# A change to a kernel

A Trainium2 kernel in raw Bass. Each change is traced through the code before it is run; then its result is given, and at the end why.

## The inputs

From the reference program:

~~~python
D_MODEL = 1024
BATCH = 1
SEQ = 1024
DEPTH = 1
DEC_BATCH = 8
DEC_SEQ = 8
PAST_LEN = 8192
PAGE_SIZE = 128
MIX_WIDTH = D_MODEL
C_CONV = MIX_WIDTH // 2
C_RWKV = MIX_WIDTH - C_CONV
HEAD_DIM = 64
N_HEADS = C_RWKV // HEAD_DIM
CONV_WIDTH = 31
D_DECAY_LORA = 64
D_AAA_LORA = 64
D_GATE_LORA = 128
D_SHIFT = 3 * C_RWKV + D_DECAY_LORA + D_AAA_LORA + D_GATE_LORA
D_IN = 2 * C_CONV + D_SHIFT
N_EXPERT_GROUPS = 4
EXPERTS_PER_GROUP = 8
TOP_K = 2
D_EXPERT = 256
RMS_EPS = 1e-6
LN_EPS = 1e-5
GN_EPS = 64e-5
RWKV_SPLITS = (C_RWKV, 2 * C_RWKV, 3 * C_RWKV, 3 * C_RWKV + D_DECAY_LORA,
               3 * C_RWKV + D_DECAY_LORA + D_AAA_LORA)
kernel_name = "hymba_conformer_rwkv7_hiermoe_step"
~~~

The reference program's inputs, by name, type and shape:

~~~text
x_prompt: float32 [1, 1024, 1024]
x_sample: float32 [8, 8, 1024]
state_conv: float32 [1, 8, 30, 512]
state_shift: float32 [1, 8, 1792]
state_wkv: float32 [1, 8, 8, 64, 64]
norm1_g: float32 [1, 1024]
w_in: float32 [1, 1024, 2816]
conv_w: float32 [1, 31, 512]
conv_b: float32 [1, 512]
conv_ln_g: float32 [1, 512]
conv_ln_b: float32 [1, 512]
mu_shift: float32 [1, 1792]
w0: float32 [1, 512]
w_decay_up: float32 [1, 64, 512]
a0: float32 [1, 512]
w_aaa_up: float32 [1, 64, 512]
w_gate_up: float32 [1, 128, 512]
k_k: float32 [1, 512]
k_a: float32 [1, 512]
r_k: float32 [1, 512]
gn_g: float32 [1, 512]
gn_b: float32 [1, 512]
w_out: float32 [1, 1024, 1024]
norm2_g: float32 [1, 1024]
w_router_group: float32 [1, 1024, 4]
b_router_group: float32 [1, 4]
w_router_expert: float32 [1, 1024, 32]
b_router_expert: float32 [1, 32]
w_exp_gate: float32 [1, 4, 8, 1024, 256]
w_exp_up: float32 [1, 4, 8, 1024, 256]
w_exp_down: float32 [1, 4, 8, 256, 1024]
norm_f_g: float32 [1024]
~~~

## The kernel

This version passes the check below. Parts that the changes do not touch are left out, as marked.

~~~python
from contextlib import ExitStack
import numpy as np
import concourse.bass as bass
from concourse import mybir
F32 = mybir.dt.float32
U32 = mybir.dt.uint32
ALU = mybir.AluOpType
ACT = mybir.ActivationFunctionType
AX = mybir.AxisListType
P = 128
D = 1024
DC = D // P
SEQ = 1024
SB, ST = 8, 8
NS = SB * ST
N = SEQ + NS
NT = SEQ // P + 1
C = 512
CT = C // P
# ... lines 20 to 38 left out
LV = 6
LV8 = 3
# ... lines 41 to 51 left out
def hybrid_decoder_step(nc, x_prompt, x_sample, state_conv, state_shift, state_wkv, norm1_g, w_in, conv_w, conv_b,
# ... lines 53 to 57 left out
    with ctx:
        def sb(name, shape, dt=F32):
            return ctx.enter_context(nc.sbuf_tensor(name, shape, dt))
        def sem(name):
            return ctx.enter_context(nc.semaphore(name))
        xn2_rows = nc.dram_tensor("xn2_rows", (N, D), F32, kind="Internal").ap()
        y_rows = nc.dram_tensor("y_rows", (N * TOPK, D), F32, kind="Internal").ap()
        ident = sb("ident", [P, P])
# ... lines 66 to 69 left out
        mask_lv = sb("mask_lv", [P, LV, 64])
        mask_lv0t = sb("mask_lv0t", [P, 64])
# ... lines 72 to 78 left out
        before = sb("before", [P, P])
# ... lines 80 to 92 left out
        def at(off, *shape):
            n = int(np.prod(shape))
            assert off + n <= ARENA, (off, n)
            v = arena[:, off:off + n]
            if len(shape) > 1:
                names = "abcdef"[:len(shape)]
                v = v.rearrange(f"p ({' '.join(names)}) -> p {' '.join(names)}",
                                **{k: s for k, s in zip(names[1:], shape[1:])})
            return v
        O_ZS = 0
        O_XN = O_ZS + ZT * N
# ... lines 104 to 109 left out
        zs = at(O_ZS, ZT, N)
        squares = at(O_ZS, D)
# ... lines 112 to 125 left out
        ps = ctx.enter_context(nc.psum_tensor("ps", [P, 8, 512], F32))
# ... lines 127 to 137 left out
        R0, K0, V0, WA0, GL0 = 0, 4, 8, 12, 13
        conv_sq = ksq
        conv_rstd = iclr[0]
        conv_sig = iclr[1]
        off = [O_HX]
        def take(*shape):
            v = at(off[0], *shape)
            off[0] += int(np.prod(shape))
            return v
        lwst = take(C)
        vst = take(CT, P)
        e_in = [take(CT, P), at(O_EX + CT * 64, CT, P)]
        e_ex, e_neg = take(CT, P), take(CT, P)
        AR = [take(CT, 2, P), at(O_EX + CT * 64 + CT * P, CT, 2, P)]
        bt, kt = take(CT, P), take(CT, P)
# ... lines 153 to 159 stand in the diff
        GK = take(2, CT, 2, 64)
# ... lines 161 to 168 stand in the diff
        s_stage = at(O_EX + CT * 64 + SB * 64, SB * P)
# ... lines 170 to 176 stand in the diff
        wout = at(O_XN, DC, D)
        xres = [at(O_HX + s * D, D) for s in range(3)]
        hres = at(O_ZS, NT, D)
        off[0] = O_ZS + NT * D
        xn2 = [take(D) for _ in range(2)]
        x2T = [take(DC, P) for _ in range(2)]
        squares2 = take(D)
        assert off[0] <= O_XN
        def pieces(ap3, ap2, hp):
            return ((ap3[:, 0:NT - 1, hp, :], ap2[:, 0:SEQ].rearrange("p (i n) -> p i n", n=P)),
                    (ap3[:, NT - 1, hp, 0:NS], ap2[:, SEQ:N]))
        w_rt = w_da[:, 0:DC * (NG + NE)].rearrange("p (c n) -> p c n", c=DC)
        b_rt = w0_all[:, 0:NG + NE]
        lg = at(O_EX, NT, NG + NE)
        O_RT = O_ZS + NT * D + 2 * D
# ... lines 192 to 230 left out
        off[0] = O_ZS + NT * D
# ... lines 232 to 243 left out
        def banks(b, n=1):
            return ps[:, b:b + n, :].rearrange("p b n -> p (b n)")
# ... lines 246 to 260 left out
        tail_psum, tail_copied = sem("tail_psum"), sem("tail_copied")
        tanh_done = sem("tanh_done")
        decay_psum, decay_sum, decay_done = sem("decay_psum"), sem("decay_sum"), sem("decay_done")
        kkr_done, iclr_psum, iclr_done, ksq_done = sem("kkr_done"), sem("iclr_psum"), sem("iclr_done"), sem("ksq_done")
        knorm_part, knorm_root, knorm_done = sem("knorm_part"), sem("knorm_root"), sem("knorm_done")
        kprep_done, kback_psum, kk_done = sem("kprep_done"), sem("kback_psum"), sem("kk_done")
        tails_out = sem("tails_out")
        cmean_psum, cdev_done, csq_done, cvar_part = (sem(n) for n in ("cmean_psum", "cdev_done", "csq_done",
                                                                       "cvar_part"))
        cvar_done, cstd_done, csig_done, cnorm_done = (sem(n) for n in (
            "cvar_done", "cstd_done", "csig_done", "cnorm_done"))
        co_done = sem("co_done")
        c_in, c_psum, e_done, prod_done = sem("c_in"), sem("c_psum"), sem("e_done"), sem("prod_done")
        prod2_done = sem("prod2_done")
# ... lines 275 to 282 stand in the diff
        def rwkv_turns(engine, turn):
            with engine.Fori(0, (NT - 1) // 2 - 1) as t:
                for q in range(2):
                    turn(2 * t + q, q, P)
            turn(NT - 3, 0, P)
            turn(NT - 2, 1, NS)
        fin_psum, fin_copied, fin_stored = sem("fin_psum"), sem("fin_copied"), sem("fin_stored")
        s_loaded, s8_psum, s8_in = sem("s_loaded"), sem("s8_psum"), sem("s8_in")
        a8_done, uv8_done, s8_done = sem("a8_done"), sem("uv8_done"), sem("s8_done")
        gmean_psum, gdev_done, gsq_done, gvar_part = (sem(n) for n in ("gmean_psum", "gdev_done", "gsq_done",
                                                                       "gvar_part"))
        gvar_done, gstd_done, grstd_done = sem("gvar_done"), sem("gstd_done"), sem("grstd_done")
        gback_psum, gback_used, rk_done, rk_psum, rk_used = (sem(n) for n in ("gback_psum", "gback_used", "rk_done",
                                                                              "rk_psum", "rk_used"))
# ... lines 297 to 331 left out
        def _(sp):
            def load_x(i):
                if i >= 3:
                    sp.wait_ge(xn_done, i - 2)
                src = x_prompt[0, i * P:(i + 1) * P, :] if i < NT - 1 else x_sample.rearrange("b t d -> (b t) d")
                sp.dma_start(x_in[i % 3][0:rows_of(i), :], src).then_inc(x_loaded[i % 3], 16)
# ... lines 338 to 397 left out
            for i in range(NT):
# ... lines 399 to 401 left out
                src = x_prompt[0, i * P:(i + 1) * P, :] if i < NT - 1 else x_sample.rearrange("b t d -> (b t) d")
                sp.dma_start(xres[i % 3][0:r, :], src).then_inc(x_loaded[i % 3], 16)
# ... lines 404 to 412 left out
            def load_expert(e, s):
                for part, (w, m) in enumerate(((w_exp_gate, DC), (w_exp_up, DC), (w_exp_down, 2))):
                    src = w[0].rearrange("g e (p c) n -> (g e) p (c n)", c=m)
                    sp.dma_start(wx[s][:, part * DC * F:(part + 1) * DC * F],
                                 src[bass.ds(e, 1), :, :].rearrange("a p n -> (a p) n"))\
# ... lines 418 to 434 left out
            def result_out(i):
                r = rows_of(i)
                sp.wait_ge(fin_done, i + 1)
                dst = y_prompt[0, i * P:(i + 1) * P, :] if i < NT - 1 else y_sample.rearrange("b t d -> (b t) d")
                sp.dma_start(dst, fin[i % 2][0:r, :]).then_inc(fin_out[i % 2], 16)
# ... lines 440 to 454 left out
        def _(pool):
# ... lines 456 to 463 left out
            link(pool.memset(ident[:, :], 0.0))
            select(ident[:, :], ALU.not_equal, 0, 1, [[-1, P]], 1.0)
# ... lines 466 to 483 left out
            link(pool.memset(mask_lv[0:64, :, :], 1.0))
            for k in range(LV):
                m = 1 << k
                blocks = [[0, 32 // m], [0, 2 * m]]
                v = mask_lv[0:64, k, :]
# ... lines 489 to 492 left out
            link(pool.memset(mask_lv0t[0:64, :], 1.0))
            select(mask_lv0t[0:64, :], ALU.is_ge, 0, 1, [[-2, 32], [0, 2]])
            select(mask_lv0t[0:64, :], ALU.is_ge, 0, -1, [[2, 32], [0, 2]])
            select(mask_lv0t[0:64, :], ALU.is_ge, -1, 0, [[0, 32], [1, 2]])
            select(mask_lv0t[0:64, :], ALU.not_equal, 0, 1, [[-1, 64]], 1.0)
# ... lines 498 to 511 left out
            link(pool.memset(head_back[:, :, :], 0.0))
            for hp in range(CT):
                select(head_back[:, hp, :], ALU.not_equal, 2 * hp, -1, [[1, 2], [0, 64]], 1.0)
            link(pool.memset(chmean[:, :], 1.0 / C))
            link(pool.memset(ones[:, :], 1.0))
            link(pool.memset(before[:, :], 1.0))
            pool.affine_select(out=before[:, :], in_=before[:, :], compare_op=ALU.is_ge, fill=0.0, base=-1,
                               pattern=[[1, P]], channel_multiplier=-1).then_inc(const_ready, 1)
            for j in range(ZT):
                q = NCONV + j
                zt = ORDER[q] - 8
                pool.wait_ge(z_ready, j + 1)
                pool.tensor_copy(lastz[:, zt, 0:1], zbuf[j % 2][:, SEQ:SEQ + 1])
                pool.tensor_copy(lastz[:, zt, 1:1 + SB], zbuf[j % 2][:, 1 + SEQ:].rearrange(
                    "p (b t) -> p b t", b=SB)[:, :, ST]).then_inc(last_done, 1)
# ... lines 527 to 532 stand in the diff
                    pool.wait_ge(c_psum, i)
                pool.tensor_copy(lwst[0:r, :].rearrange("p (a n) -> p a n", a=1), sgw[0:r, bass.ds(i, 1), :])
                if not first:
                    pool.wait_ge(tok_psum, 3 * i - 2)
                pool.tensor_copy(vst[:, :, 0:r], zs[:, V0:V0 + CT, bass.ds(i * P, r)]).then_inc(c_in, 1)
            def scaled_r_k(i, q, r, first=False):
                pool.wait_ge(e_done, i + 1)
                if not first:
                    pool.wait_ge(gk_psum, 2 * i)
                pool.tensor_tensor(AR[q][:, :, 1, 0:r], zs[:, R0:R0 + CT, bass.ds(i * P, r)], e_in[q][:, :, 0:r],
                                   ALU.mult)
                pool.tensor_tensor(kt[:, :, 0:r], zs[:, K0:K0 + CT, bass.ds(i * P, r)], e_neg[:, :, 0:r], ALU.mult)\
# ... lines 545 to 552 stand in the diff
                for c in range(2):
                    x1t(2 * i + c, c)
                scaled_r_k(i + 1, 1 - q, next_r)
            stage_in(0, P, first=True)
            scaled_r_k(0, 0, P, first=True)
            rwkv_turns(pool, pool_turn)
            x1t(2 * (NT - 1), 0)
            pool.wait_ge(fin_psum, CT + 1)
            for v, pattern, base, cm in ((r_desc, [[-1, EG]], EG, 0), (r_thr, [[P, EG]], P, 0), (r_iote, [[1, NE]], 0, 0),
                                         (r_iots, [[1, P]], 0, 0), (r_iotc, [[1, NCOL]], 0, 0),
                                         (r_val[:, 0, :, :], [[TOPK * P, NT], [1, TOPK]], 1, TOPK),
                                         (r_val[:, 1, :, :], [[P, NT], [0, TOPK]], 1, 1)):
                ins = pool.iota(v, pattern=pattern, base=base, channel_multiplier=cm,
                                allow_small_or_imprecise_dtypes=True)
            ins.then_inc(iota_done, 1)
# ... lines 568 to 601 left out
        def _(act):
# ... lines 603 to 611 left out
            def copy_T(i):
                act.wait_ge(xT_psum, i + 1)
                r = rows_of(i)
                act.activation(xnT[:, 0:4, i * P:i * P + r],
                               banks(2 * (i % 2)).rearrange("p (c n) -> p c n", c=4)[:, :, 0:r], ACT.Copy)\
# ... lines 617 to 626 left out
            for q, t in enumerate(ORDER):
                pr = banks(3 * (q % 2), 3)
                act.wait_ge(proj_done, q + 1)
                if q < NCONV:
# ... lines 631 to 637 left out
                    continue
# ... lines 639 to 643 left out
                act.activation(zb[:, 1:1 + SEQ], pr[:, 0:SEQ], ACT.Copy)
                act.activation(zb[:, 1 + SEQ:].rearrange("p (b t) -> p b t", b=SB)[:, :, 1:],
                               pr[:, SEQ:N].rearrange("p (b t) -> p b t", b=SB), ACT.Copy)
                act.activation(zb[:, 1 + SEQ:].rearrange("p (b t) -> p b t", b=SB)[:, :, 0],
                               shift0[:, t - 8, :], ACT.Copy)
                act.activation(zb[:, 0:1], stat[:, 7, 0:1], ACT.Copy).then_inc(z_ready, 1)
            act.wait_ge(zs_done, ZT)
            act.activation(zs[0:64, WA0, :], zs[0:64, WA0, :], ACT.Tanh)
            act.activation(zs[:, GL0, :], zs[:, GL0, :], ACT.Sigmoid).then_inc(tanh_done, 1)
            for h in range(2):
                act.wait_ge(tail_psum, h + 1)
                act.activation(shift_tail[0:1 + SB, h * 7 * P:(h + 1) * 7 * P], banks(6, 2)[0:1 + SB, 0:7 * P],
                               ACT.Copy).then_inc(tail_copied, 1)
            for j, rows in enumerate([HB] + [(b1 - b0) * SK for b0, b1 in TG]):
                act.wait_ge(tail_psum, 3 + j)
                act.activation(conv_tail[0:rows, j, :], banks((6, 7, 6, 7)[j])[0:rows, :], ACT.Copy)\
# ... lines 660 to 692 left out
            def exps(i, q, r, part):
                if r == P:
                    cum = ps[:, 0:2, :].rearrange("p b (h e n) -> p (b h) e n", h=2, e=2)
                else:
                    cum = banks(0).rearrange("p (h e n) -> p h e n", h=CT, e=2)
                if part == 0:
                    act.wait_ge(c_psum, i + 1)
                    act.activation(e_in[q][:, :, 0:r], cum[:, :, 0, :], ACT.Exp)
                elif part == 1:
                    act.activation(e_neg[:, :, 0:r], cum[:, :, 0, :], ACT.Exp, scale=-1.0)
                else:
                    act.activation(e_ex[:, :, 0:r], cum[:, :, 1, :], ACT.Exp).then_inc(e_done, 1)
            def tok_copies(i, r):
                for j, (dst, b) in enumerate(((vtok, 0), (btok, 1), (ktok, 0))):
                    act.wait_ge(tok_psum, 3 * i + j + 1)
# ... lines 708 to 720 stand in the diff
                    .then_inc(rhs_done, 1)
            def y_copy(i, n, c):
                act.wait_ge(y_psum, n + 1)
                act.activation(yT[:, bass.ds(i, 1), :, c * 64:c * 64 + 64].rearrange("p a h n -> p (a h) n"),
                               banks(4)[:, 0:CT * 64].rearrange("p (h n) -> p h n", h=CT), ACT.Copy)\
                    .then_inc(y_done, 1)
            act.wait_ge(co_done, CT)
# ... lines 728 to 736 stand in the diff
                    rhs_copy(2 * i + c)
                    y_copy(i, 2 * i + c, c)
            for part in range(3):
                exps(0, 0, P, part)
            rwkv_turns(act, act_turn)
            def final_copy(n, width):
                act.wait_ge(fin_psum, n + 1)
                if n:
                    act.wait_ge(fin_stored, 32 * n)
                act.activation(s_stage[0:64, 0:width], banks(0, 2)[0:64, 0:width], ACT.Copy).then_inc(fin_copied, 1)
# ... lines 747 to 754 stand in the diff
                    act.wait_ge(fin_psum, hp + 1)
                act.activation(S8, banks(7).rearrange("p (b n) -> p b n", b=SB), ACT.Copy).then_inc(s8_in, 1)
                act.wait_ge(rhs_psum, n8 + hp + 1)
                act.activation(RHS[:, hp, :], banks(2)[:, 0:64], ACT.Copy).then_inc(rhs_done, 1)
                act.wait_ge(y_psum, n8 + hp + 1)
                act.activation(yT[:, i8, hp, 0:64], banks(4)[:, 0:64], ACT.Copy).then_inc(y_done, 1)
                final_copy(hp + 1, SB * P)
            for hp in range(CT):
                act.wait_ge(gdev_done, hp + 1)
                if hp:
                    act.wait_ge(gvar_part, hp)
                for m, (y3, flat) in enumerate(pieces(yT, gn_sq, hp)):
                    ins = act.activation(flat, y3, ACT.Square)
                ins.then_inc(gsq_done, 1)
# ... lines 769 to 777 left out
            def copy_T2(i):
# ... lines 779 to 782 left out
                act.activation(x2T[i % 2][:, 0:4, 0:r], banks(4).rearrange("p (c n) -> p c n", c=4)[:, :, 0:r],
                               ACT.Copy).then_inc(xT_act, 1)
# ... lines 785 to 797 left out
            def copy_xg(u, s):
                act.wait_ge(xT_psum, 2 * NT + u + 1)
                act.activation(xgT[s % 2][:, 0:4, :], banks(2).rearrange("p (c n) -> p c n", c=4), ACT.Copy)\
                    .then_inc(xT_act, 1)
            def act_step(turn, s, ahead):
# ... lines 803 to 809 left out
                act.activation(ye[s % 2][:, 0:512], banks(5), ACT.Copy).then_inc(ye_act, 1)
# ... lines 811 to 823 left out
        def _(pe):
# ... lines 825 to 827 left out
            pe.transpose(tb[:, 0:NPR], ld_prm[0:NPR, :], ident[0:NPR, 0:NPR])
            pe.transpose(tb[:, 64:64 + W * CT], ld_cw[0:W * CT, :], ident[0:W * CT, 0:W * CT])
            for t in range(ZT):
                pe.transpose(tb[:, 192 + SB * t:192 + SB * (t + 1)], ld_shift[0:SB, t * P:(t + 1) * P],
                             ident[0:SB, 0:SB])
            for h in range(2):
                for c in range(CT):
                    ins = pe.transpose(banks(4 + h)[:, c * 4 * HB:(c + 1) * 4 * HB],
                                       ld_conv[0:4 * HB, h, c * P:(c + 1) * P], ident[0:4 * HB, 0:4 * HB])
            ins.then_inc(tables_psum, 1)
            for i in range(NT):
# ... lines 839 to 843 left out
                for c in range(DC):
                    ins = pe.transpose(banks(2 * (i % 2) + c // 4)[:, (c % 4) * P:(c % 4) * P + r],
                                       xn[i % 2][0:r, c * P:(c + 1) * P], ident[0:r, 0:r])
# ... lines 847 to 867 left out
            def tail(step, dst, srcs):
# ... lines 869 to 873 left out
                for j, src in enumerate(srcs):
                    ins = pe.transpose(dst[0:src.shape[1], j * P:(j + 1) * P], src, ident[:, :])
# ... lines 876 to 883 left out
            for i in range(NT):
# ... lines 885 to 887 left out
                pe.matmul(banks(6 + i % 2)[0:r, :], zs[0:64, WA0, i * P:i * P + r], w_da[0:64, :],
                          start=True, stop=True).then_inc(decay_psum, 1)
            kn = banks(0, 3)
            for hp in range(CT):
                if hp >= 1:
                    pe.wait_ge(iclr_done, hp)
                for n0 in range(0, N, 512):
                    n1 = min(n0 + 512, N)
                    ins = pe.matmul(banks(3, 3)[:, n0:n1], w_da[64:128, hp * P:(hp + 1) * P], zs[64:128, WA0, n0:n1],
# ... lines 897 to 944 left out
                        ins = pe.matmul(banks(0)[:, hp * P:hp * P + P], lwst[0:r, hp * P:(hp + 1) * P],
                                        tri_cum8[:, :, :].rearrange("p e t -> p (e t)"), start=True, stop=True)
                ins.then_inc(c_psum, 1)
            def to_tokens(b, src, r):
                for hp in range(CT):
                    ins = pe.transpose(banks(b)[0:r, hp * P:(hp + 1) * P], src[:, hp, 0:r], ident[:, :])
                ins.then_inc(tok_psum, 1)
            def gram(b, lhs, q, done, chunks):
                carry_waits()
                for c in range(chunks):
                    t0 = c * 64
                    for hp in range(CT):
                        for p in (0, 64):
                            ins = pe.matmul(banks(b + c)[p:p + 64, hp * P:(hp + 1) * P],
# ... lines 959 to 971 stand in the diff
                pe.wait_ge(prod_done, i + 1)
                to_tokens(1, bt, r)
                pe.wait_ge(prod2_done, i + 1)
                gram(2, bt, q, gb_psum, chunks)
                pe.wait_ge(tok_act, 3 * i + 1)
                if chunks == 2:
                    pe.wait_ge(tok_dve, 3 * i + 1)
                to_tokens(0, kt, r)
                pe.wait_ge(y_done, 2 * i + 1)
# ... lines 981 to 1014 stand in the diff
                    for hp in range(CT):
                        for p in (0, 64):
                            ins = pe.matmul(dst[p:p + 64, hp * 64:hp * 64 + 64], lhs(p, hp), rhs(p, hp),
                                            start=(fresh and m == 0 and hp == 0),
                                            stop=(last and m == len(terms) - 1), skip_group_check=True)
                return ins
            def chain(i, q, c):
# ... lines 1022 to 1028 stand in the diff
                else:
                    pe.wait_ge(tok_dve, 3 * i + 3)
                pe.wait_ge(s_done, n + 1)
                S = ST0
                group(banks(2), [
                    (lambda p, hp: GK[p:p + 64, c, hp, 0, :], lambda p, hp: vtok[p:p + 64, c, hp, :]),
                    (lambda p, hp: AR[q][p:p + 64, hp, 0, t0:t0 + 64], lambda p, hp: S[p:p + 64, hp, :]),
                ]).then_inc(rhs_psum, 1)
                if c:
                    pe.wait_ge(y_done, n + 1)
                group(banks(4), [
                    (lambda p, hp: S[p:p + 64, hp, :], lambda p, hp: AR[q][p:p + 64, hp, 1, t0:t0 + 64]),
# ... lines 1041 to 1048 stand in the diff
                group(banks(5), [(lambda p, hp: btok[p:p + 64, c, hp, :], lambda p, hp: UU[p:p + 64, hp, :])],
                      fresh=False).then_inc(s_psum, 1)
                group(banks(4), [(lambda p, hp: UU[p:p + 64, hp, :], lambda p, hp: GB[p:p + 64, c, hp, 1, :])],
                      fresh=False).then_inc(y_psum, 1)
            def pe_turn(i, q, next_r):
                prepare(i, q, P, 2)
                invert(i, 2, LV, lambda: cumulate(i + 1, next_r))
                for c in range(2):
                    chain(i, q, c)
            cumulate(0, P, first=True)
            rwkv_turns(pe, pe_turn)
            pe.wait_ge(e_done, NT)
            pe.wait_ge(s_done, 2 * (NT - 1) + 1)
            pe.wait_ge(tok_act, 3 * (NT - 1))
            pe.wait_ge(tok_dve, 3 * (NT - 1))
            for hp in range(CT):
                ins = pe.transpose(banks(0)[0:64, hp * P:(hp + 1) * P], ST0[:, hp, :], ident[:, :])
            ins.then_inc(fin_psum, 1)
            pe.wait_ge(fin_copied, 1)
# ... lines 1068 to 1074 stand in the diff
            for hp in range(CT):
                pe.wait_ge(s_loaded, 32 * (hp + 1))
                if hp:
                    pe.wait_ge(s8_in, hp)
                for b in range(SB):
                    ins = pe.transpose(banks(7)[:, b * 64:b * 64 + 64], s_raw[:, b, :], ident[0:64, 0:64])
                ins.then_inc(s8_psum, 1)
                pe.wait_ge(s8_in, hp + 1)
                pe.wait_ge(a8_done, hp + 1)
                if hp:
                    pe.wait_ge(rhs_done, n8 + hp)
                for b in range(-1, SB):
                    for p in (0, 64):
                        lhs = GK[p:p + 64, 0, hp, 0, :] if b < 0 else A8[p:p + 64, b, :]
                        rhs = vtok[p:p + 64, 0, hp, :] if b < 0 else S8[p:p + 64, b, :]
# ... lines 1090 to 1099 stand in the diff
                              start=True, stop=False, skip_group_check=True)
                    pe.matmul(banks(4)[p:p + 64, 0:64], vtok[p:p + 64, 0, hp, :], GK[p:p + 64, 0, hp, 1, :],
                              start=False, stop=False, skip_group_check=True)
                    for b in range(SB):
                        ins = pe.matmul(banks(4)[p:p + 64, b * ST:(b + 1) * ST], S8[p:p + 64, b, :],
                                        AR[0][p:p + 64, hp, 1, b * ST:(b + 1) * ST], start=False, stop=(b == SB - 1),
                                        skip_group_check=True)
                ins.then_inc(y_psum, 1)
                pe.wait_ge(uv8_done, hp + 1)
                for p in (0, 64):
                    pe.matmul(banks(5)[p:p + 64, :], btok[p:p + 64, 0, hp, :],
                              U8[p:p + 64, :, :].rearrange("p b n -> p (b n)"), start=True, stop=False)
                    ins = pe.matmul(banks(5)[p:p + 64, :], ktok[p:p + 64, 0, hp, :],
                                    V8[p:p + 64, :, :].rearrange("p b n -> p (b n)"), start=False, stop=True)
                ins.then_inc(s_psum, 1)
                pe.wait_ge(s8_done, hp + 1)
                pe.wait_ge(fin_copied, hp + 1)
                for b in range(SB):
                    ins = pe.transpose(banks(b // 4)[0:64, b % 4 * P:(b % 4 + 1) * P], S8[:, b, :], ident[:, :])
# ... lines 1119 to 1122 left out
            def over_tokens(dst, lhs, hp, src=None, **flags):
                for n0 in range(0, N, 512):
                    n1 = min(n0 + 512, N)
                    if src is not None:
                        rhs = src[:, n0:n1]
                    elif n1 < N:
# ... lines 1129 to 1131 left out
                    ins = pe.matmul(dst[:, n0:n1], lhs, rhs, **flags)
# ... lines 1133 to 1155 left out
            def project(i):
# ... lines 1157 to 1159 left out
                for half in range(2):
                    for c in range(2 * CT):
                        lhs = co[:, c, i * P:i * P + r] if c < CT else yT[:, i, c - CT, 0:r]
                        ins = pe.matmul(banks(2 * (i % 2) + half)[0:r, :], lhs, wout[:, c, half * 512:half * 512 + 512],
                                        start=(c == 0), stop=(c == 2 * CT - 1))
                ins.then_inc(o_psum, 1)
            def route(i):
# ... lines 1167 to 1171 left out
                for c in range(DC):
                    ins = pe.transpose(banks(4 + c // 4)[:, (c % 4) * P:(c % 4) * P + r],
                                       xn2[i % 2][0:r, c * P:(c + 1) * P], ident[0:r, 0:r])
# ... lines 1175 to 1208 left out
            def transpose_rows(u, turn, v):
                pe.wait_ge(xg_in[v % UN], 16 * (turn + v // UN) + 16)
                for c in range(DC):
                    ins = pe.transpose(banks(2 + c // 4)[:, (c % 4) * P:(c % 4 + 1) * P],
                                       xg[v % UN][:, c * P:(c + 1) * P], ident[:, :])
# ... lines 1214 to 1223 left out
            def pe_step(turn, s, ahead):
# ... lines 1225 to 1228 left out
                for c in range(2):
                    ins = pe.transpose(banks(4)[:, c * P:(c + 1) * P], gu[:, c * P:(c + 1) * P], ident[:, :])
# ... lines 1231 to 1247 left out
        def _(dve):
# ... lines 1249 to 1256 left out
            for m in (mask_ar, mask_ar8, mask_lv, mask_lv0t, rowmask):
# ... lines 1258 to 1305 left out
            def conv(n):
                for _ in range(n):
# ... lines 1308 to 1315 left out
                    for m, (dst, src) in enumerate(((dst_p, src_p), (dst_s, src_s))):
                        if k == 0:
                            bias = prm[:, PR["conv_b"][0] + c:PR["conv_b"][0] + c + 1]
                            dve.tensor_scalar(dst, src, w, bias, ALU.mult, ALU.add).then_inc(conv_tap, 1)
                        else:
                            dve.wait_ge(conv_tap, 2 * j + m - 1)
                            dve.scalar_tensor_tensor(out=dst, in0=src, scalar=w, in1=dst, op0=ALU.mult,
                                                     op1=ALU.add).then_inc(conv_tap, 1)
                    done[0] += 1
            for q, t in enumerate(ORDER):
                pr = banks(3 * (q % 2), 3)
                if q < NCONV:
# ... lines 1328 to 1338 left out
                    continue
# ... lines 1340 to 1402 left out
            def scaled_a(i, q, r):
                dve.wait_ge(e_done, i + 1)
                dve.tensor_tensor(AR[q][:, :, 0, 0:r], nkk[:, :, bass.ds(i * P, r)], e_ex[:, :, 0:r], ALU.mult)
            def scaled_b(i, r):
                dve.tensor_tensor(bt[:, :, 0:r], kka[:, :, bass.ds(i * P, r)], e_neg[:, :, 0:r], ALU.mult)\
                    .then_inc(prod_done, 1)
            def tok_copy(i, j, dst, b):
                dve.wait_ge(tok_psum, 3 * i + j + 1)
                src = banks(b).rearrange("p (h n) -> p h n", h=CT)
                dve.tensor_copy(dst[0:64, 1, :, :], src[64:128, :, 0:64])
                dve.tensor_copy(dst[64:128, 1, :, :], src[64:128, :, 64:128]).then_inc(tok_dve, 1)
            def masked(n, c, b, dst, psum_sem, done, mask):
                dve.wait_ge(psum_sem, n + 1)
                dve.tensor_tensor(dst[:, c, :, :, :].rearrange("p h e n -> p h (e n)"),
                                  banks(b + c).rearrange("p (h n) -> p h n", h=CT),
                                  mask[:, :, :].rearrange("p e n -> p (e n)").unsqueeze(1).broadcast_to([P, CT, P]),
                                  ALU.mult).then_inc(done, 1)
# ... lines 1420 to 1434 stand in the diff
            def new_state(n, q, c):
                dve.wait_ge(s_psum, n + 1)
                dve.tensor_tensor(ST0, banks(5)[:, 0:CT * 64].rearrange("p (h n) -> p h n", h=CT), ST0, ALU.add)\
                    .then_inc(s_sum, 1)
                dve.wait_ge(s_sum, n + 1)
                dve.tensor_tensor(ST0, ST0, e_in[q][:, :, c * 64 + 63:c * 64 + 64].broadcast_to([P, CT, 64]), ALU.mult)\
                    .then_inc(s_done, 1)
            dve.wait_ge(co_done, CT)
            def dve_turn(i, q, next_r):
                tok_copy(i, 0, vtok, 0)
                tok_copy(i, 1, btok, 1)
                for c in range(2):
                    masked(2 * i + c, c, 2, GB, gb_psum, gb_done, mask_ar)
                    plus_identity(2 * i + c, c)
                tok_copy(i, 2, ktok, 0)
                for c in range(2):
# ... lines 1451 to 1461 stand in the diff
            scaled_a(0, 0, P)
            scaled_b(0, P)
            rwkv_turns(dve, dve_turn)
            i8, n8 = NT - 1, 2 * (NT - 1)
            masked(n8, 0, 2, GB, gb_psum, gb_done, mask_ar8)
# ... lines 1467 to 1473 stand in the diff
                dve.tensor_tensor(A8, AR[0][:, hp, 0, 0:64].unsqueeze(1).broadcast_to([P, SB, 64]), seqmask[:, :, :],
                                  ALU.mult).then_inc(a8_done, 1)
                dve.wait_ge(u_psum, n8 + hp + 1)
                dve.tensor_copy(UU[:, hp, :], banks(3)[:, 0:64]).then_inc(u_done, 1)
                dve.wait_ge(u_done, n8 + hp + 1)
                if hp:
                    dve.wait_ge(s_psum, n8 + hp)
                else:
                    dve.wait_ge(tok_act, 3 * NT)
                rows = rowmask[:, :].unsqueeze(2).broadcast_to([P, SB, 64])
                dve.tensor_tensor(U8, UU[:, hp, :].unsqueeze(1).broadcast_to([P, SB, 64]), rows, ALU.mult)
                dve.tensor_tensor(V8, vtok[:, 0, hp, :].unsqueeze(1).broadcast_to([P, SB, 64]), rows, ALU.mult)\
                    .then_inc(uv8_done, 1)
                dve.wait_ge(s_psum, n8 + hp + 1)
                link(dve.tensor_tensor(S8, banks(5).rearrange("p (b n) -> p b n", b=SB), S8, ALU.add))
                dve.tensor_tensor(S8, S8, e_in[0][:, hp, 0:64].rearrange("p (b t) -> p b t", b=SB)[:, :, ST - 1]
                                  .unsqueeze(2).broadcast_to([P, SB, 64]), ALU.mult).then_inc(s8_done, 1)
# ... lines 1491 to 1575 left out
            def RED(out, a, op):
                link(dve.tensor_reduce(out, a, AX.X, op))
            def last_dim(v, n):
                return v.unsqueeze(len(v.shape)).broadcast_to([*v.shape, n])
            def first(out, values, top, n, key):
                TT(key, values, last_dim(top, n), ALU.is_equal)
                TT(key, key, r_desc[:, EG - n:].unsqueeze(1).broadcast_to([P, NT, n]), ALU.mult)
# ... lines 1583 to 1605 left out
            for k in range(TOPK):
                TT(r_oh[:, k].rearrange("p i (g e) -> p i g e", g=NG), r_o[:, k].unsqueeze(2).broadcast_to([P, NT, NG, EG]),
# ... lines 1608 to 1620 left out
            def per_expert(v):
                return v.unsqueeze(1).unsqueeze(1).broadcast_to([P, TOPK, NT, NE])
            pick(r_rank, r_c[:, 0:NT, :].unsqueeze(1).broadcast_to([P, TOPK, NT, NE]))
            pick(r_exp, per_expert(r_iote))
            TT(r_xc, last_dim(r_c[:, NT, :], EG), r_thr.unsqueeze(1).broadcast_to([P, NE, EG]), ALU.is_gt)
# ... lines 1626 to 1637 left out
            TT(r_qc, last_dim(r_rank, EG), r_thr.unsqueeze(1).broadcast_to([P, TOPK * NT, EG]), ALU.is_ge)
# ... lines 1639 to 1656 left out
            TT(r_tc, upto.unsqueeze(1).broadcast_to([P, EXTRA, NE]), last_dim(r_iotc[:, 0:EXTRA], NE), ALU.is_le)
# ... lines 1658 to 1743 left out
~~~

## The check

Each version is built for the chip and then run in the instruction-level simulator with its race detector on. The run must end, and the outputs must be finite and agree with the reference within bounds. A version can fail by a data race, a semaphore race, a deadlock, NaN or inf, wrong values, a read of memory that it has not written, or a refusal by the build. The simulator fills memory that was never written with NaN and refuses most reads of bytes that still belong to an earlier tile.

## Change 1, to the kernel above

~~~diff
--- before.py
+++ after.py
@@ -153,7 +153,7 @@
         btok = take(2, CT, 64)
         assert off[0] <= O_WIN
         off[0] = O_XR
-        PT = take(2, CT, 64)
+        MM = take(2, CT, 64)
         ktok = take(2, CT, 64)
         vtok = take(2, CT, 64)
         GB = take(2, CT, 2, 64)
@@ -161,8 +161,9 @@
         RHS, UU = take(CT, 64), take(CT, 64)
         assert off[0] <= O_XR + 5 * D
         off[0] = O_WIN + NT * C
-        XX = take(2, 2, CT, 64)
-        MM = take(2, CT, 64)
+        X = take(2, CT, 64)
+        XT = take(2, CT, P)
+        PT = at(O_ZS + WA0 * N, 2, CT, P)
         assert off[0] <= O_XR
         ST0 = at(O_EX, CT, 64)
         S8 = at(O_EX + CT * 64, SB, 64)
@@ -170,7 +171,7 @@
         s_raw = gain[0:64, :].rearrange("v (b n) -> v b n", b=SB)
         A8 = GB[:, 1, :, :, :].rearrange("p h e n -> p (h e n)").rearrange("p (b n) -> p b n", b=SB)
         U8 = GK[:, 1, :, :, :].rearrange("p h e n -> p (h e n)").rearrange("p (b n) -> p b n", b=SB)
-        V8 = XX[:, 1, :, :, :].rearrange("p x h n -> p (x h n)").rearrange("p (b n) -> p b n", b=SB)
+        V8 = PT[:, 1, :, :].rearrange("p h n -> p (h n)").rearrange("p (b n) -> p b n", b=SB)
         gn_sq = at(O_HX, N)
         gn_bonus = at(O_HX + N, N)
         gn_rstd = at(O_HX + 2 * N, N)
@@ -275,8 +276,9 @@
         tok_psum, tok_act, tok_dve = sem("tok_psum"), sem("tok_act"), sem("tok_dve")
         gb_psum, gk_psum, gb_done, gk_done, pt_done = (sem(n) for n in ("gb_psum", "gk_psum", "gb_done", "gk_done",
                                                                         "pt_done"))
-        x1t_done, m_psum, m_done, x_psum, x_done = (sem(n) for n in ("x1t_done", "m_psum", "m_done", "x_psum",
-                                                                     "x_done"))
+        x1t_done, m_psum, m_done, x_psum, x_done, xt_act = (sem(n) for n in (
+            "x1t_done", "m_psum", "m_done", "x_psum", "x_done", "xt_act"))
+        MC, XC = 2 * (LV + 1), 2 * (LV - 1)
         rhs_psum, rhs_done, u_psum, u_done = (sem(n) for n in ("rhs_psum", "rhs_done", "u_psum", "u_done"))
         s_psum, s_sum, s_done, y_psum, y_done = (sem(n) for n in ("s_psum", "s_sum", "s_done", "y_psum", "y_done"))
         pe_past_waits = sem("pe_past_waits")
@@ -527,6 +529,8 @@
             pool.wait_ge(kk_done, CT)
             pool.wait_ge(co_done, CT)
             pool.wait_ge(decay_done, NT)
+            pool.memset(PT, 0.0)
+            pool.memset(XT, 0.0)
             pool.memset(ST0, 0.0).then_inc(s_done, 1)
             def stage_in(i, r, first=False):
                 if not first:
@@ -545,8 +549,9 @@
                     .then_inc(prod2_done, 1)
             def x1t(n, c):
                 pool.wait_ge(pt_done, n + 1)
-                pool.tensor_tensor(XX[:, c, 1, :, :], PT[:, c, :, :],
-                                   mask_lv0t[:, :].unsqueeze(1).broadcast_to([P, CT, 64]), ALU.mult)\
+                pool.tensor_tensor(XT[:, c, :, :].rearrange("p h (q n) -> p (h q) n", q=2),
+                                   PT[:, c, :, :].rearrange("p h (q n) -> p (h q) n", q=2),
+                                   mask_lv0t[:, :].unsqueeze(1).broadcast_to([P, 2 * CT, 64]), ALU.mult)\
                     .then_inc(x1t_done, 1)
             def pool_turn(i, q, next_r):
                 stage_in(i + 1, next_r)
@@ -708,13 +713,14 @@
                     src = banks(b).rearrange("p (h n) -> p h n", h=CT)
                     act.activation(dst[0:64, 0, :, :], src[0:64, :, 0:64], ACT.Copy)
                     act.activation(dst[64:128, 0, :, :], src[0:64, :, 64:128], ACT.Copy).then_inc(tok_act, 1)
-            def x_copy(n, c, both=True):
+            def x_copy(n, c):
                 act.wait_ge(x_psum, n + 1)
-                src = banks(6 + c).rearrange("p (x h n) -> p x h n", x=2, h=CT)
-                if both:
-                    act.activation(XX[:, c, :, :, :], src, ACT.Copy).then_inc(x_done, 1)
-                else:
-                    act.activation(XX[:, c, 1, :, :], src[:, 1, :, :], ACT.Copy).then_inc(x_done, 1)
+                act.activation(X[:, c, :, :], banks(6 + c)[:, 256:512].rearrange("p (h n) -> p h n", h=CT), ACT.Copy)\
+                    .then_inc(x_done, 1)
+            def xt_copy(m, c):
+                act.wait_ge(m_psum, m + 1)
+                act.activation(XT[0:64, c, :, 0:64], banks(4 + c)[0:64, :].rearrange("p (h n) -> p h n", h=CT)[:, :, 0:64],
+                               ACT.Copy).then_inc(xt_act, 1)
             def rhs_copy(n):
                 act.wait_ge(rhs_psum, n + 1)
                 act.activation(RHS, banks(2)[:, 0:CT * 64].rearrange("p (h n) -> p h n", h=CT), ACT.Copy)\
@@ -728,9 +734,14 @@
             act.sem_inc(y_done, 1)
             def act_turn(i, q, next_r):
                 tok_copies(i, P)
-                for k in range(1, LV):
+                for k in range(1, LV + 1):
                     for c in range(2):
-                        x_copy(2 * (LV - 1) * i + 2 * (k - 1) + c, c, k < LV - 1)
+                        if k >= 2:
+                            xt_copy(MC * i + 2 * k + c, c)
+                    if k == LV:
+                        break
+                    for c in range(2):
+                        x_copy(XC * i + 2 * (k - 1) + c, c)
                     if k <= 3:
                         exps(i + 1, 1 - q, next_r, k - 1)
                 for c in range(2):
@@ -747,8 +758,11 @@
             final_copy(0, CT * P)
             i8, n8 = NT - 1, 2 * (NT - 1)
             tok_copies(i8, NS)
-            for k in range(1, LV8):
-                x_copy(2 * (LV - 1) * i8 + k - 1, 0, k < LV8 - 1)
+            for k in range(1, LV8 + 1):
+                if k >= 2:
+                    xt_copy(MC * i8 + k, 0)
+                if k < LV8:
+                    x_copy(XC * i8 + k - 1, 0)
             for hp in range(CT):
                 act.wait_ge(s8_psum, hp + 1)
                 if hp:
@@ -959,13 +973,15 @@
                                             lhs[p:p + 64, hp, t0:t0 + 64], AR[q][p:p + 64, hp, :, t0:t0 + 64],
                                             start=True, stop=True)
                     ins.then_inc(done, 1)
-            def each(dst, lhs, rhs):
+            def pairs(dst, lhs, rhs):
+                for hp in range(CT):
+                    ins = pe.matmul(dst[:, hp * 64:hp * 64 + 64], lhs[:, hp, :], rhs[:, hp, :], start=True, stop=True)
+                return ins
+            def transpose_x(c):
                 carry_waits()
                 for hp in range(CT):
-                    for p in (0, 64):
-                        ins = pe.matmul(dst[p:p + 64, hp * 64:hp * 64 + 64], lhs(p, hp), rhs(p, hp),
-                                        start=True, stop=True)
-                return ins
+                    ins = pe.transpose(banks(4 + c)[0:64, hp * P:(hp + 1) * P], X[:, c, hp, :], ident[:, :])
+                ins.then_inc(m_psum, 1)
             def prepare(i, q, r, chunks):
                 pe.wait_ge(e_done, i + 1)
                 to_tokens(0, vst, r)
@@ -981,34 +997,34 @@
                 pe.wait_ge(s_done, 2 * i + 1)
                 gram(4, kt, q, gk_psum, chunks)
             def invert(i, chunks, levels, meanwhile=None):
-                for k in range(levels):
+                for c in range(chunks):
+                    pe.wait_ge(pt_done, 2 * i + c + 1)
+                    for hp in range(CT):
+                        ins = pe.transpose(banks(6 + c)[:, hp * P:(hp + 1) * P], PT[:, c, hp, :], ident[:, :])
+                    ins.then_inc(m_psum, 1)
+                for k in range(1, levels):
                     for c in range(chunks):
-                        if k == 0:
-                            pe.wait_ge(pt_done, 2 * i + c + 1)
-                            ins = each(banks(6 + c), lambda p, hp: PT[p:p + 64, c, hp, :],
-                                       lambda p, hp: ident[p:p + 64, p:p + 64])
+                        if k == 1:
+                            pe.wait_ge(m_done, MC * i + c + 1)
+                            pairs(banks(6 + c), PT[:, c, :, :], MM[:, c, :, :]).then_inc(m_psum, 1)
                         else:
-                            if k == 1:
-                                pe.wait_ge(m_done, 2 * LV * i + c + 1)
-                                pe.wait_ge(x1t_done, 2 * i + c + 1)
-                                X = MM[:, c, :, :]
-                            else:
-                                pe.wait_ge(x_done, 2 * (LV - 1) * i + chunks * (k - 2) + c + 1)
-                                X = XX[:, c, 0, :, :]
-                            ins = each(banks(6 + c), lambda p, hp: PT[p:p + 64, c, hp, :],
-                                       lambda p, hp: X[p:p + 64, hp, :])
-                        ins.then_inc(m_psum, 1)
-                    if k == 0:
-                        continue
+                            pe.wait_ge(x_done, XC * i + chunks * (k - 2) + c + 1)
+                            pairs(banks(6 + c), PT[:, c, :, :], X[:, c, :, :])
+                            if k == 2:
+                                pe.wait_ge(gk_done, 2 * i + c + 1)
+                            transpose_x(c)
                     if k == 1 and meanwhile:
                         meanwhile()
                     for c in range(chunks):
-                        pe.wait_ge(m_done, 2 * LV * i + chunks * k + c + 1)
-                        if k < levels - 1:
-                            each(banks(6 + c), lambda p, hp: XX[p:p + 64, c, 1, hp, :],
-                                 lambda p, hp: MM[p:p + 64, c, hp, :])
-                        each(banks(6 + c)[:, 256:512], lambda p, hp: MM[p:p + 64, c, hp, :],
-                             lambda p, hp: XX[p:p + 64, c, 1, hp, :]).then_inc(x_psum, 1)
+                        pe.wait_ge(m_done, MC * i + chunks * k + c + 1)
+                        if k == 1:
+                            pe.wait_ge(x1t_done, 2 * i + c + 1)
+                        else:
+                            pe.wait_ge(xt_act, XC * i + chunks * (k - 2) + c + 1)
+                        pairs(banks(6 + c)[:, 256:512], XT[:, c, :, :], MM[:, c, :, :]).then_inc(x_psum, 1)
+                for c in range(chunks):
+                    pe.wait_ge(x_done, XC * i + chunks * (levels - 2) + c + 1)
+                    transpose_x(c)
             def group(dst, terms, fresh=True, last=True):
                 carry_waits()
                 for m, (lhs, rhs) in enumerate(terms):
@@ -1022,7 +1038,8 @@
                 n = 2 * i + c
                 t0 = c * 64
                 if c == 0:
-                    pe.wait_ge(x_done, 2 * (LV - 1) * (i + 1))
+                    pe.wait_ge(m_done, MC * i + MC)
+                    pe.wait_ge(xt_act, XC * i + XC)
                     pe.wait_ge(tok_act, 3 * i + 3)
                     pe.wait_ge(gb_done, 2 * i + 2)
                     pe.wait_ge(gk_done, 2 * i + 2)
@@ -1041,8 +1058,7 @@
                     (lambda p, hp: vtok[p:p + 64, c, hp, :], lambda p, hp: GK[p:p + 64, c, hp, 1, :]),
                 ], last=False)
                 pe.wait_ge(rhs_done, n + 1)
-                each(banks(3), lambda p, hp: XX[p:p + 64, c, 1, hp, :], lambda p, hp: RHS[p:p + 64, hp, :])\
-                    .then_inc(u_psum, 1)
+                pairs(banks(3), XT[:, c, :, :], RHS).then_inc(u_psum, 1)
                 group(banks(5), [(lambda p, hp: ktok[p:p + 64, c, hp, :], lambda p, hp: vtok[p:p + 64, c, hp, :])],
                       last=False)
                 pe.wait_ge(u_done, n + 1)
@@ -1068,7 +1084,8 @@
             i8, n8 = NT - 1, 2 * (NT - 1)
             prepare(i8, 0, NS, 1)
             invert(i8, 1, LV8)
-            pe.wait_ge(x_done, 2 * (LV - 1) * i8 + LV8 - 1)
+            pe.wait_ge(m_done, MC * i8 + LV8 + 1)
+            pe.wait_ge(xt_act, XC * i8 + LV8 - 1)
             pe.wait_ge(tok_act, 3 * i8 + 3)
             pe.wait_ge(gb_done, n8 + 1)
             pe.wait_ge(gk_done, n8 + 1)
@@ -1090,10 +1107,8 @@
                         ins = pe.matmul(banks(2)[p:p + 64, 0:64], lhs, rhs, start=(b < 0), stop=(b == SB - 1))
                 ins.then_inc(rhs_psum, 1)
                 pe.wait_ge(rhs_done, n8 + hp + 1)
-                for p in (0, 64):
-                    ins = pe.matmul(banks(3)[p:p + 64, 0:64], XX[p:p + 64, 0, 1, hp, :], RHS[p:p + 64, hp, :],
-                                    start=True, stop=True)
-                ins.then_inc(u_psum, 1)
+                pe.matmul(banks(3)[:, 0:64], XT[:, 0, hp, :], RHS[:, hp, :], start=True, stop=True)\
+                    .then_inc(u_psum, 1)
                 pe.wait_ge(u_done, n8 + hp + 1)
                 for p in (0, 64):
                     pe.matmul(banks(4)[p:p + 64, 0:64], UU[p:p + 64, hp, :], GB[p:p + 64, 0, hp, 1, :],
@@ -1420,15 +1435,29 @@
             def plus_identity(n, c):
                 dve.wait_ge(gb_done, n + 1)
                 for p in (0, 64):
-                    ins = dve.tensor_tensor(PT[p:p + 64, c, :, :], GB[p:p + 64, c, :, 0, :],
+                    ins = dve.tensor_tensor(PT[p:p + 64, c, :, p:p + 64], GB[p:p + 64, c, :, 0, :],
                                             ident[p:p + 64, p:p + 64].unsqueeze(1).broadcast_to([64, CT, 64]),
                                             ALU.add)
                 ins.then_inc(pt_done, 1)
-            def level_mask(n, k, c):
-                dve.wait_ge(m_psum, n + 1)
-                dve.tensor_tensor(MM[:, c, :, :], banks(6 + c)[:, 0:CT * 64].rearrange("p (h n) -> p h n", h=CT),
-                                  mask_lv[:, k, :].unsqueeze(1).broadcast_to([P, CT, 64]), ALU.mult)\
-                    .then_inc(m_done, 1)
+            def odd_xt(c):
+                return dve.tensor_copy(XT[64:128, c, :, 64:128],
+                                       banks(4 + c)[0:64, :].rearrange("p (h n) -> p h n", h=CT)[:, :, 64:128])
+            def level_mask(m, k, c):
+                dve.wait_ge(m_psum, m + 1)
+                if k == 0:
+                    for p in (0, 64):
+                        ins = dve.tensor_tensor(MM[p:p + 64, c, :, :], banks(6 + c)[p:p + 64, :].rearrange(
+                            "p (h n) -> p h n", h=CT)[:, :, p:p + 64],
+                            mask_lv[p:p + 64, k, :].unsqueeze(1).broadcast_to([64, CT, 64]), ALU.mult)
+                else:
+                    ins = dve.tensor_tensor(MM[:, c, :, :], banks(6 + c)[:, 0:CT * 64].rearrange(
+                        "p (h n) -> p h n", h=CT), mask_lv[:, k, :].unsqueeze(1).broadcast_to([P, CT, 64]), ALU.mult)
+                if k >= 2:
+                    ins = odd_xt(c)
+                ins.then_inc(m_done, 1)
+            def last_xt(m, c):
+                dve.wait_ge(m_psum, m + 1)
+                odd_xt(c).then_inc(m_done, 1)
             def u_copy(n):
                 dve.wait_ge(u_psum, n + 1)
                 dve.tensor_copy(UU, banks(3)[:, 0:CT * 64].rearrange("p (h n) -> p h n", h=CT)).then_inc(u_done, 1)
@@ -1451,11 +1480,11 @@
                     masked(2 * i + c, c, 4, GK, gk_psum, gk_done, mask_ar)
                 for k in range(LV):
                     for c in range(2):
-                        level_mask(2 * LV * i + 2 * k + c, k, c)
-                    if k == LV - 2:
-                        scaled_a(i + 1, 1 - q, next_r)
-                    if k == LV - 1:
-                        scaled_b(i + 1, next_r)
+                        level_mask(MC * i + 2 * k + c, k, c)
+                for c in range(2):
+                    last_xt(MC * i + 2 * LV + c, c)
+                scaled_a(i + 1, 1 - q, next_r)
+                scaled_b(i + 1, next_r)
                 for c in range(2):
                     u_copy(2 * i + c)
                     new_state(2 * i + c, q, c)
@@ -1467,7 +1496,8 @@
             plus_identity(n8, 0)
             masked(n8, 0, 4, GK, gk_psum, gk_done, mask_ar8)
             for k in range(LV8):
-                level_mask(2 * LV * i8 + k, k, 0)
+                level_mask(MC * i8 + k, k, 0)
+            last_xt(MC * i8 + LV8, 0)
             for hp in range(CT):
                 if hp:
                     dve.wait_ge(y_psum, n8 + hp)
~~~

### Trace

1. Hunks in order.
- MM (2,CT,64) takes PT's old place at O_XR.
- XX and MM give way to X (512 floats) and XT (1024). PT becomes (2,CT,128) at O_ZS + WA0*N.
- V8 becomes PT[:,1].
- Semaphore xt_act is added, with MC=14 and XC=10.
- Pool gets two memsets, and `x1t` writes 128-wide blocks.
- ACT: `x_copy` reads columns 256:512 only; `xt_copy` reads banks 4+c; the loops reach LV or LV8.
- PE: `each` becomes `pairs`; `transpose_x` is added; `invert` is rewritten; the waits of `chain` and the sample part change.
- DVE: `plus_identity`, `level_mask`, `odd_xt` and `last_xt` change, and `scaled_a/b` move later.

2. Space. X+XT is 512+1024=1536 floats, the same as XX+MM before (1024+512). MM has PT's old size. PT starts at float 12*1088=13056 of zs and ends at 14080; the GL0 row starts at 13*1088=14144. So the sigmoid row is untouched, and R, K and V (rows 0 to 11) lie below. V8 needs 8*64=512, and PT[:,1] has 4*128=512.

3. Is row WA0 dead when Pool clears PT? Its printed readers are the in-place Tanh and the decay matmuls on rows 0:64 and the iclr matmuls on 64:128. Pool first waits `decay_done, NT` and `kk_done, CT`. The lines that link iclr to kk_done are left out. The name `kka`, a product with the iclr factor, places them after the iclr matmuls, though no printed line shows it.

4. Are the memsets ordered before `plus_identity` on DVE? That waits gb_done, which needs gb_psum. PE's first gram comes after `prod2_done, i+1`, which Pool increments after the memsets. Each Q7 core works through its own partitions in order, so the prod2_done completion covers the clears. Off-diagonal PT blocks are therefore written zeros and never NaN. `x1t` masks all 128 columns, so XT's off-diagonal blocks are zeros too.

5. Algebra. Transposing the block-diagonal PT gives PT^T blocks, and level 0 takes `[:, :, p:p+64]` on partitions p, which matches the old PT.T @ I. `pairs(banks(6+c), PT, MM)` contracts 128 rows. Zeros remove the other head, leaving PT_p^T MM_p as before. The next product is XT^T MM = X MM, the old first product. The old second product MM^T XT is its transpose, now made by `transpose_x`: out[n, q] = X[q, n] on partitions 0:64. Columns 0:64 belong to the even head (ACT, to XT[0:64]) and 64:128 to the odd head (DVE, to XT[64:128]). The last level now makes X as well, and the closing transpose yields the final XT.

6. m_psum per full turn: 2 transposes, 2 at k=1, 2 each for k=2..5 (8), 2 at the end, so 14 = MC. DVE increments m_done 12 times in the levels plus 2 in `last_xt`, 14 as well. x_psum is 5*2=10 = XC. xt_act runs k=2..6, giving 10. At i=0, k=2, c=0, ACT waits m_psum 5; PE's fifth increment is the k=2 c=0 transpose. At k=6, c=1 it waits 14, the last one. At i=3, k=4, c=1, PE waits xt_act 30+4+1+1=36, the sixth of that turn, which is ACT's k=4 c=1.

7. Sample turn, base 14*8=112 for m and 80 for x. m_psum gives 1+1+1+1 = LV8+1. DVE waits 113 to 115, then `last_xt` 116. ACT waits m_psum 115 (k=2) and 116 (k=3). PE waits xt_act 81 before the k=2 product, x_done 82 before the last transpose, then m_done 116 and xt_act 82. All are reachable.

8. Deadlock by order? ACT after k=1 needs c_psum for the next tile; PE runs `meanwhile()` at k=1 before its second loop, and ACT has finished both x_copies by then. At k=2 PE waits gk_done, which DVE posts before its levels. `scaled_a` now follows `last_xt` and needs e_done i+2, which ACT gives at k=3. No cycle is found among the printed waits; cumulate's own waits are left out and unchanged.

9. Overwrites. MM at level k is written after m_psum k, behind PE's reads in level k-1. X at level k is written after x_psum k, behind both the product and the transpose that read it. XT is rewritten after m_psum of a transpose that follows the product reading XT. XT from `x1t` is consumed before ACT touches it, because PE waits x1t_done at k=1. The next turn's PT is written after gb_psum, which PE issues after its last PT read. V8 is written by DVE after PE has long passed x1t_done of the last full turn.

10. PSUM banks. Banks 4+c hold the GK gram until `gk_done, 2*i+c+1`, waited before the first `transpose_x(c)`. At later levels PE has waited both m_done and xt_act before refilling them. `chain` waits m_done MC*i+14 and xt_act XC*i+10, so banks 4 and 5 are free for y and state. In banks 6+c, DVE reads 0:256 before PE writes 256:512, by the m_done wait; ACT's read of 256:512 ends before PE's next write, by x_done.

11. Do ACT and DVE meet in one bank? `xt_copy` reads banks(4+c)[0:64], and `odd_xt` reads the same bank and partitions. Both wait only on m_psum, so nothing orders them. The Trainium skill's PSUM page says two engines reading one bank × quadrant at once collide, read against read included. The printed token copies take different quadrants (0:64 against 64:128), so they are no precedent. DVE first does its bank 6+c mask, which usually separates them; in `last_xt` nothing stands in front. On silicon this is a hazard. As a data race in the usual sense, two reads change nothing, and the printed lines do not show whether the detector counts them. It stays open.

12. `each` called carry_waits and `pairs` does not; the body is left out. Printed full-height transposes such as `to_tokens(0, kt, r)` follow two waits without it. The printed calls sit with 64-row or 64-column work (`gram`, `group`, `transpose_x`), while every `pairs` loads a full 128×128 operand. MATMULs run in program order; LDWEIGHTS may run ahead only if row groups do not conflict or into the background buffer, which leaves a small doubt.

13. Legality. The [128,64] transpose takes a 128×128 identity and gives [64,128] fp32. DVE and ACT take one PSUM input each, and shifting partitions 0:64 to 64:128 is already done by the token copies. Pool touches SBUF only.

14. Weighing. Counts, algebra and buffer reuse hold. The riskiest new access is the unordered pair of bank 4+c reads. Both are reads, and the refill is closed by `pe.wait_ge(m_done, MC*i + chunks*k + c + 1)` with the xt_act wait. The forecast is a pass, with a bank-conflict report as the main alternative.

Verdict before the run: it passes the check (chance of passing: 73 in 100).

### Result

The version failed with a data race.

~~~text
PsumBankConflict: PSUM bank conflict (core 0): Activation READ(ps) and the earlier DVE READ(ps) both use PSUM bank 4, partitions 0-31, and nothing orders them: the earlier instruction is DVE instruction #444 and engine Activation is only synchronized with DVE instructions through #442.
Prior Instruction I-6520 : DVE TensorCopy out=[dt.float32@arena_set+3036152:[[46900, 64], [128, 4], [1, 64]]] in=[dt.float32@ps_set+2112:[[4096, 64], [128, 4], [1, 64]]]  update:S[m_done]++1
Current Instruction I-1308 : ACT Activation wait:S[m_psum]>=R[Activation_tmp_1305] out=[dt.float32@arena_set+34488:[[46900, 64], [128, 4], [1, 64]]] in=[dt.float32@ps_set+2048:[[4096, 64], [128, 4], [1, 64]], 0, 1, 0] func=ActivationFunctionType.Copy  update:S[xt_act]++1
~~~

## Trying a fix

Step 11 found this fault. DVE I-6520 is `odd_xt(0)`, reading from `ps_set+2112`; ACT I-1308 is `xt_copy`, reading from `ps_set+2048`. Both use bank 4. ACT must wait for `m_done` at the same index, covering `c=1`, `last_xt` and the sample turn.

~~~diff
--- before.py
+++ after.py
@@ -720,4 +720,5 @@
             def xt_copy(m, c):
                 act.wait_ge(m_psum, m + 1)
+                act.wait_ge(m_done, m + 1)
                 act.activation(XT[0:64, c, :, 0:64], banks(4 + c)[0:64, :].rearrange("p (h n) -> p h n", h=CT)[:, :, 0:64],
                                ACT.Copy).then_inc(xt_act, 1)
~~~

DVE posts `m_done` on each `odd_xt`, with the index that `xt_copy` uses; PE refills only after `xt_act`. Both reads become ordered at every level. DVE needs only `m_psum` there, so no printed cycle appears, and no count or space changes. Remaining risks are a later fault hidden by the first, chiefly the missing `carry_waits` in `pairs`, or a left-out dependency. A pass is likely. Chance of passing: 87 in 100.

The patched version passed the check.

The run confirms that ordering ACT behind DVE removes the reported conflict and that no other fault follows in the check; on a chip it was not run. The added wait cures the fault and leaves the split copies in place, but gives up their overlap. "ACT must wait" is too strong: DVE waiting for `xt_act` before `odd_xt` would order them too. The kept `m_psum` wait is now redundant, since `m_done` implies it.

## Why change 1 failed

The deciding rule is on the Trainium skill's PSUM page: two engines on one bank × quadrant must be ordered, reads against reads and disjoint columns included. Before the change, ACT and DVE shared only bank 6+c in the inversion. PE's `m_done` wait before `x_psum`, and its `x_done` wait before the next `m_psum` on that bank, ordered them.

A chip would be harmed when the reads overlap: that page measured ScalarE-read with VectorE-read raising `PSUM_COLLISION` and mostly returning wrong data.

The trace in hindsight. Step 11 found the exact pair and the right rule, then weakened it with "As a data race in the usual sense, two reads change nothing" and left the point open, although the page it cited includes reads against reads. Step 14 then ranked the pair as a mere alternative to a pass.

Step 11 also leaned on the bank 6+c mask that "usually separates them". That is timing, not an order, and it noted itself that `last_xt` has not even that. Its comparison was sound: the token copies use different quadrants. That contrast should have decided the case.

Step 12 left a doubt about `pairs` lacking `carry_waits()`. The patched version calls `pairs` the same way, so the check does not object; whether a chip would is not shown. The counts of steps 2, 6 and 7 recount correctly.

Step 8 has one false clause, which does not bear on the failure: ACT has not finished the k = 1 `x_copy` calls when PE runs `meanwhile()`. They wait for `x_psum`, which PE posts in the second loop, after `meanwhile()`. No cycle follows from this among the printed waits, because PE issues `meanwhile()` without waiting for those copies.

To carry over. When a change splits the evacuation of one PSUM tile between ScalarE and VectorE, check that the halves lie in different banks or quadrants, or that a semaphore orders the two engines. A shared wait on the producer, disjoint columns or both being reads do not suffice.
